# A change to a kernel

A Trainium2 kernel in Tile. Each change is traced through the code before it is run; then its result is given, and at the end why.

## The inputs

From the reference program:

~~~python
D_MODEL = 1024
BATCH = 1
SEQ = 256
DEPTH = 2
GRID_W = 64
CTX_LEN = 256
D_FF = 2816
CONV_WIDTH = 31
CONV_PAD = (CONV_WIDTH - 1) // 2
N_Q_HEADS = 16
N_KV_HEADS = 4
HEAD_DIM = 64
WINDOW = 128
BLOCK = 128
ROPE_BASE = 10000.0
NORM_EPS = 1e-6
N_MOD = 9
N_CONV_LAYERS = (DEPTH + 1) // 2
N_ATTN_LAYERS = DEPTH // 2
Q_DIM = N_Q_HEADS * HEAD_DIM
KV_DIM = N_KV_HEADS * HEAD_DIM
kernel_name = "hybrid_conv_swa_macaron_prefix_trunk"
_drawn_inputs = setup_inputs
def setup_inputs(seed: int = 0) -> dict:
    key = jax.random.key(seed)
    ks = jax.random.split(key, 32)
    f32 = jnp.float32
    def nrm(k, shape, s):
        return jax.random.normal(k, shape, f32) * s
    D, F = D_MODEL, D_FF
    NC, NA = N_CONV_LAYERS, N_ATTN_LAYERS
    return {
        "x": nrm(ks[0], (BATCH, SEQ, D), 1.0),
        "c": nrm(ks[1], (BATCH, D), 1.0),
        "ctx": nrm(ks[2], (BATCH, CTX_LEN, D), 1.0),
        "c_ctx": nrm(ks[3], (D,), 1.0),
        "norm_g": 1.0 + nrm(ks[4], (DEPTH, 3, D), 0.05),
        "ada_w": nrm(ks[5], (DEPTH, D, N_MOD * D), D ** -0.5),
        "ada_b": nrm(ks[6], (DEPTH, N_MOD * D), 0.02),
        "ffn1_wi": nrm(ks[7], (DEPTH, D, 2 * F), D ** -0.5),
        "ffn1_wo": nrm(ks[8], (DEPTH, F, D), F ** -0.5),
        "ffn2_wi": nrm(ks[9], (DEPTH, D, 2 * F), D ** -0.5),
        "ffn2_wo": nrm(ks[10], (DEPTH, F, D), F ** -0.5),
        "conv_pw1_w": nrm(ks[11], (NC, D, 2 * D), D ** -0.5),
        "conv_pw1_b": nrm(ks[12], (NC, 2 * D), 0.02),
        "conv_dw_w": nrm(ks[13], (NC, CONV_WIDTH, D), CONV_WIDTH ** -0.5),
        "conv_dw_b": nrm(ks[14], (NC, D), 0.02),
        "conv_ln_g": 1.0 + nrm(ks[15], (NC, D), 0.05),
        "conv_ln_b": nrm(ks[16], (NC, D), 0.02),
        "conv_pw2_w": nrm(ks[17], (NC, D, D), D ** -0.5),
        "conv_pw2_b": nrm(ks[18], (NC, D), 0.02),
        "attn_w_qkv": nrm(ks[19], (NA, D, Q_DIM + 2 * KV_DIM), D ** -0.5),
        "attn_w_o": nrm(ks[20], (NA, Q_DIM, D), Q_DIM ** -0.5),
        "attn_sink": nrm(ks[21], (NA, N_Q_HEADS), 1.0),
        "final_g": 1.0 + nrm(ks[22], (D,), 0.05),
    }
def setup_inputs(seed=0):
    import zlib
    import numpy as np
    out = dict(_drawn_inputs(seed))
    spreads = {}
    factors = {'conv_pw1_b': 8.0,
     'conv_dw_b': 5.915,
     'conv_ln_g': 2.692,
     'conv_ln_b': 7.995,
     'conv_pw2_b': 4.608,
     'attn_sink': 24.715}
    for name, (base, spread) in spreads.items():
        noise = np.random.default_rng([zlib.crc32(name.encode()), seed]).standard_normal(out[name].shape)
        drawn = base * np.exp(spread * noise) if base else spread * noise
        out[name] = __import__('jax').numpy.asarray(drawn.astype(out[name].dtype))
    for name, factor in factors.items():
        out[name] = (out[name] * factor).astype(out[name].dtype)
    return out
~~~

## The kernel

This version passes the check below. Parts that the changes do not touch are left out, as marked.

~~~python
from contextlib import ExitStack
from itertools import chain
import numpy as np
import concourse.bass as bass
import concourse.tile as tile
from concourse import mybir
from concourse.masks import make_identity
from concourse._compat import with_exitstack
F32 = mybir.dt.float32
F32R = mybir.dt.float32r
BF16 = mybir.dt.bfloat16
AF = mybir.ActivationFunctionType
ALU = mybir.AluOpType
P = 128
D = 1024
CT = D // P
T = 256
NFF = 22
GROUPS = ((0, 8), (8, 15), (15, 22))
CW = 31
UW = T + CW - 1
EPS = 1e-6
NEG = -1.0e30
HP = 400
LNF = (9, 3)
SEQ2 = ("A0 A1 A2 r A3 A4 B d0 A5 L a3 a0 A6 b3 b0 h a5 a2 a1 b5 L b2 b1 a4 a6 a7 b4 b6 A7 b7 h l1 l0 R1 v1 "
        "v1 v1 C1 C0 L v1 m1 v1 v1 v1 R1 R1 v1 v1 m0 v1 R1 v1 v1 v1 v1 R1 v1 P2 v1 v1 v1 v1 P3 v1 v1 v1 v1 v1 "
        "v1 v1 v1 v1 v1 R1 v1 v1 v1 v1 R1 v1 v1 h v1 v1 R1 E2 v1 v1 L v1 v1 v1 v1 v1 h v1 R1 v1 v1 L R1 v1 v1 "
        "R1 v1 v1 v1 h v1 L K v1 R1 v1 v1 v1 v1 v1 v1 v1 v1 D v1 v1 v1 h v1 R1 v1 v1 R1 v1 v1 v1 v1 v1 v1 v1 "
        "v1 E3 R1 v1 v1 v1 P4 L P5 v1 R1 E5 v1 S5 P6 v1 h v1 E4 P7 v1 v1 S4 T504 v1 v1 v1 L T504 T504 R1 v1 "
        "T504 v1 E6 h v1 R1 L R1 T504 v1 v1 v1 v1 v1 v1 v1 v1 v1 v1 v1 h v1 S6 v1 T504 v1 v1 v1 v1 v1 R1 T604 "
        "v1 R1 v1 T604 v1 L T504 v1 v1 v1 v1 v1 T604 v1 v1 v1 R1 E7 v1 T604 h L Q1 S7 h T604 T504 v1 v1 R1 "
        "T604 v1 T604 v1 v1 z3 v1 G5 d1 F502 L h T704 v1 v1 v1 T704 T604 v1 G6 T704 v1 v1 v1 T704 v1 L T704 "
        "v1 z3 v1 T704 v1 v1 T704 T704 v1 F602 v1 h z3 H70 F701 z3 v1 T404 R1 v1 v1 v1 v1 R1 s R1 z3 q v1 v1 "
        "R1 v1 z3 v1 v1 L v1 z3 v1 v1 v1 h v1 R1 v1 v1 T404 H71 M v1 W T404 v1 z3 v1 T404 v1 n0 n1 v1 R1 v1 "
        "v1 v1 o0 L n2 v1 v1 v1 o1 v1 z3 n3 v1 T404 v1 T404 o2 z3 v1 n5 o3 v1 v1 h v1 n4 z3 R1 o5 v1 T404 "
        "T404 n6 F712 v1 v1 v1 o4 v1 n7 o6 F412 o7 v1 z3 v1 v1")
SEQ3 = ("T406 U T401 T504 V I4 T503 J4 M0 M1 K0 M2 I5 T607 J5 K1 M3 K2 M4 I6 K3 T707 J6 M5 K4 M6 I7 K5 x008 J7 r M7 "
        "K6 K7 L0 x008 x104 B a0 a1 b0 a2 b1 a3 b2 x104 h0 a4 b3 a5 b4 x108 a6 b5 a7 b6 b7 e0 x208 E0 e1 L0 x208 E1 "
        "x308 h0 x308 E3 t0 A0 e2 L0 x402 A1 X0 x404 N0 E2 h0 x406 A2 X1 x404 N1 E4 C0 L0 x506 A3 X2 x505 N2 C1 h0 "
        "x505 A4 X3 x606 N3 E5 C2 x604 D0 O0 A5 X4 x606 N4 e6 C3 L0 A6 X5 x702 N5 E6 C4 h0 x703 D1 O1 A7 X6 x702 N6 "
        "C5 L0 x703 A8 X7 x703 N7 C6 h0 x703 D2 O2 A9 X8 W00 N8 e7 C7 A10 X9 W01 N9 E7 C8 W02 D3 O3 A11 X10 W10 N10 "
        "C9 L0 W11 A12 X11 W03 N11 C10 h0 W12 D4 O4 A13 X12 W04 N12 C11 f0 W13 A14 X13 W14 N13 C12 W20 D5 O5 A15 X14 "
        "W21 N14 C13 W22 X15 W05 N15 C14 W23 W24 D6 O6 W15 C15 W25 W06 W16 W26 D7 O7 L0 h0 W07 W17 W27 Z0 Z1 Z2 Z3 "
        "L0 Z4 Z5 y0 p0 p1 p2 p3 Z6 h0 y1 p4 p5 p6 Z7 p7 Q w7 R w5")
LP1 = range(8)
LPD = range(8)
KS, KP = 20, 5
LAG = 3
Q = (0, 1)
QP = range(6)
SEQ = ("c1 g00 g10 c1 g20 c2 g01 g11 g21 c1 w12 x00 y00 w1 x01 y01 w5 x10 q0 x11 y10 w2 y11 d0 q1 a0 w1 r0 d1 b0 "
       "s00 r1 V00 s10 V10 h0 u00 R0 R1 u10 w8 n00 a1 o00 n01 s20 b1 o01 V20 h1 n02 u20 m10 a2 o02 m11 b2 h2 s01 "
       "Z01 c1 m12 a3 m20 b3 h3 s11 z11 c2 f4 m21 m22 s21 z21 a4 m30 b4 h4 m31 m32 a5 m40 b5 h5 m41 m42 a6 m50 b6 "
       "h6 L4 m51 m52 a7 m60 b7 h7 m61 m62 m70 m71 m72")
NQ = 34
AH = (2, 2, 2, 3)
FIN = ((0, 0), (2, 0), (4, 0), (6, 0))
NFF0 = 3
PC = (5, 6, 7)
HALF = 4
PH = 2
CH = P // PH
TQ = T // PH
J = (CW - 2 + PH) // PH + 1
UQ = TQ + J - 1
UN = {2: 16, 4: 12}[PH]
NU = PH * J // UN
MS = {getattr(mybir.EngineType, e) for e in ("SP", "PE", "Pool", "Activation", "DVE")}
LAT = slice(0, T)
CTX = slice(T, 2 * T)
SL = (LAT, CTX)
O_ADAB = 0
O_NG = O_ADAB + 144
O_PW1B = O_NG + 48
O_DWW = O_PW1B + 16
O_DWB = O_DWW + CT * CW
O_LNG = O_DWB + 8
O_LNB = O_LNG + 8
O_PW2B = O_LNB + 8
O_FG = O_PW2B + 8
O_CC = O_FG + 8
O_DWBP = O_CC + 16
N_PAR = O_DWBP + len(PC) * PH
@with_exitstack
def trunk(ctx, tc, a, out):
    nc = tc.nc
    const = ctx.enter_context(tc.tile_pool(name="const", bufs=1))
    rawp = ctx.enter_context(tc.tile_pool(name="rawp", bufs=2))
    hip = ctx.enter_context(tc.tile_pool(name="hip", bufs=4))
    lop = ctx.enter_context(tc.tile_pool(name="lop", bufs=4))
    adap = ctx.enter_context(tc.tile_pool(name="adap", bufs=3))
    work = ctx.enter_context(tc.tile_pool(name="work", bufs=2))
    small = ctx.enter_context(tc.tile_pool(name="small", bufs=2))
    hp = ctx.enter_context(tc.tile_pool(name="hp", bufs=1))
    mp = ctx.enter_context(tc.tile_pool(name="mp", bufs=1))
    ps = ctx.enter_context(tc.tile_pool(name="ps", bufs=5, space=bass.MemoryType.PSUM))
    pv = ctx.enter_context(tc.tile_pool(name="pv", bufs=1, space=bass.MemoryType.PSUM))
    pn = ctx.enter_context(tc.tile_pool(name="pn", bufs=2, space=bass.MemoryType.PSUM))
    par = const.tile([P, N_PAR], F32, name="par")
    X = const.tile([P, CT, 2 * T], F32, name="X")
    HH = hp.tile([P, CT, 2 * T], F32R, name="HH")
    HL = hp.tile([P, CT, 2 * T], F32R, name="HL")
    HHf = HH.bitcast(F32)
    srow = const.tile([P, 2, D], F32, name="srow")
    junk = const.tile([P, D], BF16, name="junk")
    ident = const.tile([P, P], F32, name="ident")
    onesr = const.tile([P, P], F32R, name="onesr")
    ones = onesr.bitcast(F32)
    k1024 = const.tile([P, 1], F32, name="k1024")
    epsk = const.tile([P, 1], F32, name="epsk")
    nhalf = const.tile([P, 4], F32, name="nhalf")
    scol = const.tile([P, CT, 32], F32, name="scol")
    cols = [const.tile([P, 72, 2], F32, name=f"cols{l}") for l in range(2)]
    sink = const.tile([P, 16], F32, name="sink")
    sink8 = const.tile([P, 16], F32, name="sink8")
    nc.sync.dma_start(out=par, in_=a["par"])
    make_identity(nc, ident)
    nc.vector.memset(ones, 1.0)
    nc.vector.memset(k1024, 1.0 / D)
    nc.vector.memset(epsk, EPS / P)
    nc.vector.memset(nhalf, -0.5)
    nc.vector.memset(scol, 0.0)
    def pcol(off, i):
        return par[:, off + i:off + i + 1]
    stream = []
    got = []
    raws = []
    def by_kt(t):
        return t.rearrange("p (q z n) -> p z q n", q=2, z=2)
    def fetch(n):
        while len(raws) < min(n, len(stream)):
            ap, sz, eng = stream[len(raws)]
            raw = rawp.tile([P, 2048], F32, tag="raw", name="raw")
            nc.sync.dma_start(out=raw[:, :sz], in_=ap)
            raws.append(raw)
    def load_half(q):
        i = len(got) if q == 0 else len(got) - 1
        ap, sz, eng = stream[i]
        if q == 0:
            fetch(i + 1)
            got.append((hip.tile([P, 2048], F32R, tag="hi", name="hi"), lop.tile([P, 2048], F32R, tag="lo", name="lo")))
        raw, (hi, lo) = raws[i], got[i]
        h = sz // 2
        nc.scalar.activation(out=hi[:, q * h:(q + 1) * h], in_=raw[:, q * h:(q + 1) * h], func=AF.Copy)
        m = h if eng is nc.vector else h // 2
        for z in range(q * h, (q + 1) * h, m):
            eng.tensor_tensor(out=lo[:, z:z + m], in0=raw[:, z:z + m], in1=hi.bitcast(F32)[:, z:z + m], op=ALU.subtract)
        if q:
            raws[i] = None
            fetch(i + 2)
    def load(n):
        while len(got) < min(n, len(stream)):
            i = len(got)
            fetch(i + 1)
            ap, sz, eng = stream[i]
            raw = raws[i]
            raws[i] = None
            hi = hip.tile([P, 2048], F32R, tag="hi", name="hi")
            lo = lop.tile([P, 2048], F32R, tag="lo", name="lo")
            hf = hi.bitcast(F32)
            h = sz // (4 if i >= len(stream) - NQ else 2)
            m = h if eng is nc.vector else sz // 4
            for q in range(0, sz, h):
                w = h
                nc.scalar.activation(out=hi[:, q:q + w], in_=raw[:, q:q + w], func=AF.Copy)
                for z in range(q, q + w, m):
                    e = min(z + m, q + w)
                    eng.tensor_tensor(out=lo[:, z:e], in0=raw[:, z:e], in1=hf[:, z:e], op=ALU.subtract)
            got.append((hi, lo))
    used = [0]
    def block(ahead=2):
        i = used[0]
        used[0] += 1
        load(i + 1 + ahead)
        b = got[i]
        got[i] = None
        return b
    def add(aps, pool=()):
        for k, (ap, sz) in enumerate(aps):
            stream.append((ap, sz, nc.gpsimd if k in pool else nc.vector))
    def add_ffn(l, w, pool):
        aps = []
        for gi, (lo_, hi_) in enumerate(GROUPS):
            aps += [(a[f"wi{w}_{l}"][j], 2048) for j in range(lo_, hi_)]
            aps += [(a[f"wo{w}_{l}_{gi}"][cp], 2 * (hi_ - lo_) * P) for cp in range(4)]
        add(aps, pool)
    EDGE = (0, 1, 2, 30, 31, 32, 33)
    add_ffn(0, 1, tuple(range(4, 30, 2)) + EDGE[3:])
    add([(a["pw1"][i], 2048) for i in range(8)], LP1)
    add([(a["dwd"][k], UN * P) for k in range(NU * len(PC) + 2)], LPD)
    add([(a["pw2"][i], 2048) for i in range(4)], range(4))
    add_ffn(0, 2, range(34))
    add_ffn(1, 1, range(34))
    add([(a["qkv"][i], 2048) for i in range(6)], QP)
    add([(a["wo"][i], 2048) for i in range(4)], range(3))
    add_ffn(1, 2, EDGE[2:])
    def mm3(o, wh, wl, xh, xl, first, last):
        nc.tensor.matmul(o, wh, xh, start=first, stop=False)
        nc.tensor.matmul(o, wh, xl, start=False, stop=False)
        return nc.tensor.matmul(o, wl, xh, start=False, stop=last)
    def split(src, hi, lo, hif):
        i_ = nc.scalar.activation(out=hi, in_=src, func=AF.Copy)
        return i_, nc.vector.tensor_tensor(out=lo, in0=src, in1=hif, op=ALU.subtract)
    todo = [(0, t) for t in range(16, 72)] + [(1, t) for t in range(72)]
    LATONLY = set((1, t) for t in range(40, 72))
    done = [0]
    def ada(n):
        for _ in range(n):
            if done[0] >= len(todo):
                return
            l, t = todo[done[0]]
            done[0] += 1
            wt = adap.tile([P, D], F32, tag="adaw", name="adaw")
            nc.sync.dma_start(out=wt, in_=a[f"adaT{l}"][t])
            for s in range(1 if (l, t) in LATONLY else 2):
                nc.vector.tensor_tensor_reduce(
                    out=junk, in0=wt, in1=srow[:, s, :], scale=1.0, scalar=pcol(O_ADAB, 72 * l + t),
                    op0=ALU.mult, op1=ALU.add, accum_out=cols[l][:, t, s:s + 1])
    def ada_until(l, t):
        while done[0] < len(todo) and todo[done[0]] <= (l, t - 1):
            ada(1)
    accj = const.tile([P, 2 * T], F32, name="accj")
    acc = [accj[:, SL[s]] for s in range(2)]
    def accum(s, c, tail=False):
        if c == 0:
            nc.scalar.activation(out=acc[s], in_=X[:, c, SL[s]], func=AF.Square)
        else:
            sq = work.tile([P, T], F32, tag="sq", name="sq")
            nc.scalar.activation(out=sq, in_=X[:, c, SL[s]], func=AF.Square)
            if tail and c == CT - 1:
                return sq
            nc.vector.tensor_tensor(out=acc[s], in0=acc[s], in1=sq, op=ALU.add)
    def bcast(cl, dst):
        dg = small.tile([P, 2, P], F32, tag="dg", name="dg")
        for b in range(2):
            nc.vector.tensor_scalar(out=dg[:, b], in0=ident, scalar1=cl[:, b:b + 1], scalar2=None, op0=ALU.mult)
        return nc.tensor.matmul(dst[:, 0:2 * P], ones, dg.rearrange("p b k -> p (b k)"), start=True, stop=True)
    powed = [None]
    def rstd_root(s, sq=None):
        parts = [acc[s]] if sq is None else [acc[s], sq]
        pc = pn.tile([P, 512], F32, tag="pn", name="pn")
        for b in range(2):
            for k, z in enumerate(parts):
                nc.tensor.matmul(pc[:, b:b + 1], z[:, b * P:(b + 1) * P], k1024, start=k == 0, stop=k == len(parts) - 1)
        return root_of(pc)
    def root_of(pc):
        v = small.tile([P, 2], F32, tag="v", name="v")
        nc.vector.tensor_scalar(out=v, in0=pc[:, 0:2], scalar1=EPS, scalar2=None, op0=ALU.add)
        r = small.tile([P, 2], F32, tag="r", name="r")
        powed[0] = nc.gpsimd.tensor_tensor(out=r, in0=v, in1=nhalf[:, 0:2], op=ALU.pow)
        return r
    def rstd(s, sq=None, r=None):
        r = rstd_root(s, sq) if r is None else r
        R = pn.tile([P, 512], F32, tag="pn", name="pn")
        bcast(r, R)
        return R
    coef = {}
    def coefs(l, i):
        if (l, i) not in coef:
            ada_until(l, 24 * i + 16)
            A = small.tile([P, CT, 2], F32, tag="A", name="A")
            ns = 1 if (l, i) == (1, 2) else 2
            for s in range(ns):
                nc.vector.scalar_tensor_tensor(
                    out=A[:, :, s], in0=cols[l][:, 24 * i + 8:24 * i + 16, s], scalar=1.0,
                    in1=par[:, O_NG + 24 * l + 8 * i:O_NG + 24 * l + 8 * i + 8], op0=ALU.add, op1=ALU.mult)
            coef[l, i] = A
        return coef[l, i]
    def norm(s, l, i, r=None):
        coefs(l, i)
        with tc.high_priority(offset=HP):
            R = rstd(s) if r is None else r
            for c in range(CT):
                modulate(s, c, l, i, R[:, :T])
    def modulate_a(s, c, l, i, R, two=0):
        t2 = work.tile([P, T], F32, tag=("t2", "sq")[two * c % 2], name="t2")
        nc.vector.scalar_tensor_tensor(out=t2, in0=X[:, c, SL[s]], scalar=coef[l, i][:, c, s:s + 1], in1=R,
                                       op0=ALU.mult, op1=ALU.mult)
        sh = cols[l][:, 24 * i + c, s:s + 1]
        normed[1] = nc.scalar.activation(out=HH[:, c, SL[s]], in_=t2, func=AF.Identity, bias=sh, scale=1.0)
        return t2, sh
    def modulate_b(s, c, t2, sh):
        return nc.vector.scalar_tensor_tensor(out=HL[:, c, SL[s]], in0=t2, scalar=sh, in1=HHf[:, c, SL[s]],
                                              op0=ALU.add, op1=ALU.subtract)
    def modulate(s, c, l, i, R):
        normed[0] = modulate_b(s, c, *modulate_a(s, c, l, i, R))
    normed = [None, None]
    def hgate(l, i):
        ada_until(l, 24 * i + 24)
        g = small.tile([P, CT, 2], F32, tag="g", name="g")
        ns = 1 if (l, i) == (1, 2) else 2
        nc.vector.tensor_scalar(out=g[:, :, :ns], in0=cols[l][:, 24 * i + 16:24 * i + 24, :ns], scalar1=0.5,
                                scalar2=None, op0=ALU.mult)
        return g
    def residual(s, c, psrc, gate):
        return nc.vector.scalar_tensor_tensor(out=X[:, c, SL[s]], in0=psrc, scalar=gate, in1=X[:, c, SL[s]],
                                              op0=ALU.mult, op1=ALU.add)
    XG = []
    def ffn(l, i, streams, pre_ctx, mid, per_block, begun=None, later=None):
        w = 1 if i == 0 else 2
        both = slice(0, 2 * T) if len(streams) == 2 else LAT
        MH = mp.tile([P, CT, 2 * T], F32R, tag="mh", name="MH")
        ML = mp.tile([P, CT, 2 * T], F32R, tag="ml", name="ML")
        MHf = MH.bitcast(F32)
        order = [None]
        def ordered():
            k = AH[2 * l + i // 2]
            if order[0] is None:
                return block(ahead=k)
            fetch(used[0] + k + 1)
            with tc.issue_after(order[0].ins):
                return block(ahead=k)
        def paced():
            with tc.issue_after(order[0].ins):
                per_block()
        def glu(blk, kk, sl, inter):
            hi, lo = blk
            n = sl.stop - sl.start
            g = ps.tile([P, 512], F32, tag="ps", name="g")
            u = ps.tile([P, 512], F32, tag="ps", name="u")
            def one(dst, q, kt):
                o = (q * 8 + kt) * P
                mm3(dst[:, :n], hi[:, o:o + P], lo[:, o:o + P], HH[:, kt, sl], HL[:, kt, sl], kt == 0, kt == 7)
            if inter:
                for kt in range(CT):
                    one(g, 0, kt)
                    one(u, 1, kt)
            else:
                for kt in range(CT):
                    one(g, 0, kt)
                for kt in range(CT):
                    one(u, 1, kt)
            glu_end(g, u, kk, sl)
        def glu_end(g, u, kk, sl):
            n = sl.stop - sl.start
            sg = work.tile([P, 512], F32, tag="sg", name="sg")
            nc.scalar.activation(out=sg[:, :n], in_=g[:, :n], func=AF.Silu)
            mt = work.tile([P, 512], F32, tag="mt", name="mt")
            nc.vector.tensor_tensor(out=mt[:, :n], in0=sg[:, :n], in1=u[:, :n], op=ALU.mult)
            order[0] = split(mt[:, :n], MH[:, kk, sl], ML[:, kk, sl], MHf[:, kk, sl])[1]
        def outp(blk, n, cp, sl, gate, last):
            nonlocal fin
            hi, lo = blk
            w_ = sl.stop - sl.start
            for cc in range(2):
                c = 2 * cp + cc
                o_ = ps.tile([P, 512], F32, tag="ps", name="o")
                for kk in range(n):
                    o = (cc * n + kk) * P
                    mm3(o_[:, :w_], hi[:, o:o + P], lo[:, o:o + P], MH[:, kk, sl], ML[:, kk, sl], kk == 0, kk == n - 1)
                for s in streams:
                    if SL[s].start >= sl.start and SL[s].stop <= sl.stop:
                        order[0] = residual(s, c, o_[:, SL[s].start - sl.start:SL[s].stop - sl.start], gate[:, c, s:s + 1])
                        if last:
                            fin = accum(s, c, len(streams) == 1)
                            if len(streams) == 1:
                                if c % 4 == 0:
                                    XG.append(adap.tile([P, 4, T], F32, tag="adaw", name="XG"))
                                nc.scalar.activation(out=XG[c // 4][:, c % 4], in_=X[:, c, LAT], func=AF.Copy, scale=pcol(O_FG, c))
        gate = fin = None
        for gi, (j0, j1) in enumerate(GROUPS):
            j = j0
            if gi == 0 and begun:
                for k, (g, u) in enumerate(begun):
                    glu_end(g, u, k, both)
                j = j0 + len(begun)
                begun = g = u = None
            elif gi == 0:
                hb = [block(), block()]
                if len(streams) == 2:
                    for k in range(2):
                        glu(hb[k], k, LAT, k == 0)
                    pre_ctx()
                    for k in range(2):
                        glu(hb[k], k, CTX, k == 0)
                else:
                    for k in range(2):
                        glu(hb[k], k, LAT, k == 0)
                hb = None
                j = j0 + 2
            while j < j1:
                b = ordered()
                glu(b, j - j0, both, False)
                if j < j1 - 1 - (gi == 2):
                    paced()
                j += 1
            if gate is None:
                gate = hgate(l, i)
            last = gi == 2
            two = last and len(streams) == 2
            for cp in range(2 if two else 4):
                b = ordered()
                outp(b, j1 - j0, cp, both, gate, last)
                if not last:
                    paced()
# ... lines 397 to 408 left out
    R0 = work.tile([P, 2, T], F32, tag="mt", name="R0")
    sel = const.tile([P, 2], F32, name="sel")
    A0 = small.tile([P, CT, 2], F32, tag="A", name="A")
    coef[0, 0] = A0
    b1 = const.tile([P, CT], F32, name="b1")
    gu = [[pv.tile([P, 512], F32, tag="pv", name="gu") if 2 * k + q == 5 else ps.tile([P, 512], F32, tag="ps", name="gu")
           for q in range(2)] for k in range(NFF0)]
    chunks = []
    def warm(n):
        for _ in range(n):
            nc.tensor.matmul(gu[2][1][:, 0:P], ones, ident, start=True, stop=True)
    def load_chunk():
        j = len(chunks)
        if j in (0, 2, 6):
            big.append(mp.tile([P, 2, CT, 256], F32, tag=("mh", "ml", None, "mh")[j // 2], name="ch"))
        if j == 4:
            ch = [srow[:, q].rearrange("p (k n) -> p k n", n=256) for q in range(2)]
        elif j == 5:
            cr = rawp.tile([P, 2048], F32, tag="raw", name="chr")
# ... lines 428 to 437 left out
    def cols_a(c):
        pa = pn.tile([P, 512], F32, tag="pn", name="pa")
        for k in range(2):
            for q in range(4):
                kt = 2 * q + k
                nc.tensor.matmul(pa[32 * q:32 * q + 32, 0:256], scol[:, kt, :], chunks[c][kt // 4][:, kt % 4], start=k == 0,
                                 stop=k == 1)
        asb = work.tile([P, 512], F32, tag="sg", name="asb")
        nc.scalar.activation(out=asb[:, 0:256], in_=pa[:, 0:256], func=AF.Copy)
        asbs[c] = (pa, asb)
    def cols_b(c):
        pa, asb = asbs.pop(c)
        for b in range(2):
            nc.tensor.matmul(pa[:, 256 + 2 * b:258 + 2 * b], asb[:, b * P:(b + 1) * P], sel, start=True, stop=True)
        nc.vector.tensor_scalar(out=A0[:, c, :], in0=pa[:, 258:260], scalar1=b1[:, c:c + 1], scalar2=pcol(O_NG, c),
                                op0=ALU.add, op1=ALU.mult)
        nc.vector.tensor_scalar(out=cols[0][:, c, :], in0=pa[:, 256:258], scalar1=pcol(O_ADAB, c), scalar2=None, op0=ALU.add)
    def modulate2(c):
        t2 = [work.tile([P, T], F32, tag=g, name="t2") for g in ("t2", "sq")]
        sh = [cols[0][:, c, s:s + 1] for s in range(2)]
        for s in range(2):
            nc.vector.scalar_tensor_tensor(out=t2[s], in0=X[:, c, SL[s]], scalar=A0[:, c, s:s + 1], in1=gu[2][0][:, SL[s]] if c == 0 else R0[:, s],
                                           op0=ALU.mult, op1=ALU.mult)
        for s in range(2):
            nc.scalar.activation(out=HH[:, c, SL[s]], in_=t2[s], func=AF.Identity, bias=sh[s], scale=1.0)
            nc.vector.scalar_tensor_tensor(out=HL[:, c, SL[s]], in0=t2[s], scalar=sh[s], in1=HHf[:, c, SL[s]],
                                           op0=ALU.add, op1=ALU.subtract)
    def first_mm(c, k, z=(0, 3)):
        hi, lo = hb[k]
        for w, h in ((hi, HH), (hi, HL), (lo, HH))[z[0]:z[1]]:
            for q in range(2):
                o = (q * 8 + c) * P
                nc.tensor.matmul(gu[k][q], w[:, o:o + P], h[:, c, :], start=c == 0 and h is HH and w is hi,
                                 stop=c == 7 and w is lo)
    big, hb = [], []
    with tc.manual_schedule(engines=MS):
# ... lines 474 to 482 left out
        pc = pn.tile([P, 512], F32, tag="pn", name="pn")
        xx = [(hip, lop)[s].tile([P, CT, T], F32, tag=("hi", "lo")[s], name="xx") for s in range(2)]
        rs = [const.tile([P, 2], F32, name=f"r{s}") for s in range(2)]
        def squares(v):
            s, h = v // 10, v % 10
            z, c = xx[s], 4 * h
            xs = X[:, c:c + 4, SL[s]]
            nc.scalar.activation(out=z[:, c:c + 2], in_=xs[:, :2], func=AF.Square)
            nc.vector.tensor_tensor(out=z[:, c + 2:c + 4], in0=xs[:, 2:], in1=xs[:, 2:], op=ALU.mult)
            nc.vector.tensor_tensor(out=z[:, c:c + 2], in0=z[:, c:c + 2], in1=z[:, c + 2:c + 4], op=ALU.add)
        def sums(v):
            s, h = v // 10, v % 10
            z, c = xx[s], 4 * h
            for b in range(2):
                o = 4 * s + 2 * b + h
                if h == 0:
                    nc.tensor.matmul(pc[:, o:o + 1], ones, epsk, start=True, stop=False)
                for k in range(2):
                    nc.tensor.matmul(pc[:, o:o + 1], z[:, c + k, b * P:(b + 1) * P], k1024, start=k == 0 and h == 1, stop=k == 1)
        def root(s):
            r = rs[s]
            nc.vector.tensor_reduce(out=r, in_=pc[:, 4 * s:4 * s + 4].rearrange("p (b h) -> p b h", h=2),
                                    axis=mybir.AxisListType.X, op=ALU.add)
            nc.gpsimd.tensor_tensor(out=r, in0=r, in1=nhalf[:, 0:2], op=ALU.pow)
        dgs = []
        def diag(s):
            dgs.append(small.tile([P, 2, P], F32, tag="dg", name="dg"))
            nc.vector.tensor_tensor(out=dgs[s], in0=ident[:, None, :].to_broadcast([P, 2, P]),
                                    in1=rs[s][:, :, None].to_broadcast([P, 2, P]), op=ALU.mult)
        def spread(s):
            nc.tensor.matmul(gu[2][0][:, SL[s]], ones, dgs[s].rearrange("p b k -> p (b k)"), start=True, stop=True)
        def keep(s):
            nc.scalar.activation(out=R0[:, s], in_=gu[2][0][:, SL[s]], func=AF.Copy)
        def fetch0(v):
            i, z = v // 10, v % 10
            if z == 0:
                if i == 2:
                    raws.append([adap.tile([P, 2, 512], F32, tag="adaw", name="rawz") for _ in range(2)])
                else:
                    t = rawp.tile([P, 2048], F32, tag="raw", name="raw")
                    raws.append([by_kt(t)[:, q] for q in range(2)])
            nc.sync.dma_start(out=raws[i][z], in_=by_kt(stream[i][0])[:, z])
        def split0(k, v):
            i, z = v // 10, v % 10
            if z == 0 and k == "s":
                got.append((hip.tile([P, 2048], F32R, tag="hi", name="hi"), lop.tile([P, 2048], F32R, tag="lo", name="lo")))
# ... lines 529 to 555 left out
    Dt = mp.tile([P, CT, 2 * T], F32, tag="mh", name="Dt")
    U = mp.tile([P, CT, max(2 * UW, 2 * PH * UQ)], F32, tag="ml", name="U")
    UV = U[:, :, :2 * UW].rearrange("p c (s w) -> p c s w", s=2)
    UP = U[:, :, :2 * PH * UQ].rearrange("p c (h s w) -> p c h s w", h=PH, s=2)
# ... lines 560 to 562 left out
    SK = adap.tile([P, 2, 2 * T], F32, tag="adaw", name="SK")
    S1, K0 = SK[:, 0], SK[:, 1]
    def pw1_mm(cs, kts, sl, first=True):
        for kt in kts:
            for blk, u, g in cs:
                hi, lo = blk
                for q, dst in enumerate((u, g)):
                    o = (q * 8 + kt) * P
                    mm3(dst[:, :sl.stop - sl.start], hi[:, o:o + P], lo[:, o:o + P], HH[:, kt, sl], HL[:, kt, sl], kt == 0, kt == 7)
    def pw1_end(u, g, c, sl):
        n = sl.stop - sl.start
        sg = work.tile([P, 512], F32, tag="sg", name="sg")
# ... lines 575 to 591 left out
    def wk(c, k):
        return pcol(O_DWW, c * CW + k)
    def dview(c, a_, b_):
        return Dt[:, c, a_ * T:b_ * T].rearrange("p (s t) -> p s t", t=T)
    lag = []
    def stats(c, a_, b_):
        q = slice(a_ * T, b_ * T)
        d = Dt[:, c, q]
        if c == 0:
            nc.vector.tensor_copy(out=S1, in_=d)
            nc.scalar.activation(out=accj, in_=d, func=AF.Square)
            return
        nc.vector.tensor_tensor(out=S1[:, q], in0=S1[:, q], in1=d, op=ALU.add)
        sq = work.tile([P, 512], F32, tag="sg", name="sqj")
        nc.scalar.activation(out=sq[:, q], in_=d, func=AF.Square)
        lag.append([LAG, lambda: nc.vector.tensor_tensor(out=accj[:, q], in0=accj[:, q], in1=sq[:, q], op=ALU.add)])
    def step(n=1):
        for z in lag:
            z[0] -= n
        while lag and lag[0][0] <= 0:
            lag.pop(0)[1]()
    ended = set()
    def taps_v(c, a_, b_, ks=0):
        At = pv.tile([P, 512], F32, tag="pv", name="A").rearrange("p (s t) -> p s t", t=T)
        def src(k, z=slice(a_, b_)):
            return UV[:, c, z, k:k + T]
        def taps(k0, k1, z=slice(a_, b_)):
            for k in range(k0, k1):
                d = At[:, z]
                if k == 0:
                    nc.vector.tensor_scalar(out=d, in0=src(k, z), scalar1=wk(c, k), scalar2=None, op0=ALU.mult)
                else:
                    nc.vector.scalar_tensor_tensor(out=d, in0=src(k, z), scalar=wk(c, k), in1=d, op0=ALU.mult, op1=ALU.add)
                yield
# ... lines 626 to 638 left out
    def taps_p(c, a_, b_):
        def some(a_, b_, k0, k1):
            n = b_ - a_
            A_ = dview(c, a_, b_)
            if k0 == 1:
                nc.scalar.activation(out=A_, in_=UV[:, c, a_:b_, 0:T], func=AF.Identity, scale=wk(c, 0), bias=pcol(O_DWB, c))
            for k in range(k0, k1, 2):
                pr = adap.tile([P, 2, 2, T], F32, tag="adaw", name="pr")
                for q in range(2):
                    nc.scalar.activation(out=pr[:, q, :n], in_=UV[:, c, a_:b_, k + q:k + q + T], func=AF.Copy, scale=wk(c, k + q))
                for q in range(2):
                    nc.gpsimd.tensor_tensor(out=A_, in0=A_, in1=pr[:, q, :n], op=ALU.add)
                yield
# ... lines 652 to 658 left out
        def __init__(self):
            self.gens = []
        def pump(self, n):
            while n > 0 and self.gens:
                try:
                    next(self.gens[0])
                    n -= 1
                    if self is qv:
                        step()
                except StopIteration:
                    self.gens.pop(0)
    qv, qp = Queue(), Queue()
    UHL = []
    def upart(z, c):
        if c == HALF:
            return z[:, len(PC) * 2 * PH * UQ:][:, :UW]
        i = PC.index(c) * 2 * PH * UQ
        return z[:, i:i + 2 * PH * UQ].rearrange("p (h s w) -> p h s w", h=PH, s=2)
    def split_u(c):
        if not UHL:
            UHL.append(hip.tile([P, 2048], F32R, tag="hi", name="UH"))
            UHL.append(lop.tile([P, 2048], F32R, tag="lo", name="UL"))
        split(UV[:, HALF, 1] if c == HALF else UP[:, c], upart(UHL[0], c), upart(UHL[1], c), upart(UHL[0].bitcast(F32), c))
    def taps_t(c):
        o_ = ps.tile([P, 512], F32, tag="ps", name="o")
# ... lines 684 to 701 left out
    def spread(c, half=None):
        for s in range(2) if half is None else (half,):
            for h in range(PH):
                d = Dt[h * CH:(h + 1) * CH, c, s * T:(s + 1) * T].rearrange("p (t q) -> p t q", q=PH)
                for p in range(PH):
                    r = slice(p * CH, (p + 1) * CH)
                    b = O_DWBP + PC.index(c) * PH + h
                    nc.scalar.activation(out=d[:, :, p], in_=gone[c][r, h, s], func=AF.Identity, bias=par[r, b:b + 1], scale=1.0)
    def centre(c, a_, b_):
        q = slice(a_ * T, b_ * T)
        if c == HALF:
            nc.vector.scalar_tensor_tensor(out=Dt[:, c, q], in0=gone[c].rearrange("p h s t -> p (h s t)")[:, :T],
                                           scalar=pcol(O_DWB, c), in1=K0[:, q], op0=ALU.add, op1=ALU.subtract)
        else:
            nc.vector.tensor_tensor(out=Dt[:, c, q], in0=Dt[:, c, q], in1=K0[:, q], op=ALU.subtract)
        stats(c, a_, b_)
    def ln_stat(s):
        pc = pn.tile([P, 512], F32, tag="pn", name="pn")
        for z, o in ((S1[:, SL[s]], 0), (acc[s], 2)):
            for b in range(2):
                nc.tensor.matmul(pc[:, o + b:o + b + 1], z[:, b * P:(b + 1) * P], k1024, start=True, stop=True)
        return pc
    def ln_root(pc):
        m = small.tile([P, 2], F32, tag="mr", name="m")
        nc.vector.tensor_copy(out=m, in_=pc[:, 0:2])
        v = small.tile([P, 2], F32, tag="v", name="v")
        nc.vector.tensor_tensor(out=v, in0=m, in1=m, op=ALU.mult)
        nc.vector.scalar_tensor_tensor(out=v, in0=pc[:, 2:4], scalar=EPS, in1=v, op0=ALU.add, op1=ALU.subtract)
        r = small.tile([P, 2], F32, tag="r", name="r")
        nc.gpsimd.tensor_tensor(out=r, in0=v, in1=nhalf[:, 0:2], op=ALU.pow)
        return m, r
    def ln_scale(s, c, R):
        t2 = work.tile([P, T], F32, tag="t2", name="t2")
        nc.vector.tensor_tensor(out=t2, in0=Dt[:, c, SL[s]], in1=R[:, T:], op=ALU.subtract)
        nc.vector.tensor_tensor(out=t2, in0=t2, in1=R[:, :T], op=ALU.mult)
        y = work.tile([P, T], F32, tag="sq", name="sq")
        nc.scalar.activation(out=y, in_=t2, func=AF.Silu, scale=pcol(O_LNG, c), bias=pcol(O_LNB, c))
        nc.scalar.activation(out=HH[:, c, SL[s]], in_=y, func=AF.Copy)
        return y
    def ln_low(s, c, y):
        nc.vector.tensor_tensor(out=HL[:, c, SL[s]], in0=y, in1=HHf[:, c, SL[s]], op=ALU.subtract)
    def ln(s):
        with tc.high_priority(offset=HP):
            m, r = ln_root(ln_stat(s))
            R = pn.tile([P, 512], F32, tag="pn", name="pn")
            bcast(m, R[:, T:])
            bcast(r, R)
            for c in range(CT):
                ln_low(s, c, ln_scale(s, c, R))
    def proj(blk, cp, s, gate, bias):
        hi, lo = blk
        for cc in range(2):
            c = 2 * cp + cc
            o_ = ps.tile([P, 512], F32, tag="ps", name="o")
# ... lines 756 to 760 left out
            else:
                y = work.tile([P, 512], F32, tag="mt", name="y")[:, :T]
# ... lines 763 to 769 left out
    def new_ug():
        return [ps.tile([P, 512], F32, tag="ps", name="ug") for _ in range(2)]
    def take():
        i = used[0]
        used[0] += 1
        b = got[i]
        got[i] = None
        return b
    load(used[0] + 2)
    with tc.manual_schedule(engines=MS):
        st = {}
        both = slice(0, 2 * T)
        def put(k, *v):
            st[k] = v[0] if len(v) == 1 else v
        def begin(c, sl):
            st["g", c] = [take() if sl != CTX else st.pop(("w", c)), *new_ug()]
            if sl == LAT:
                st["w", c] = st["g", c][0]
        def lat(k):
            if k == 0:
                for c in range(2):
                    begin(c, LAT)
            pw1_mm([st["g", c] for c in range(2)], (k,), LAT)
        def ctx_(c):
            begin(c, CTX)
            pw1_mm([st["g", c]], range(8), CTX)
        def full(c):
            begin(c, both)
            pw1_mm([st["g", c]], range(8), both)
        def end(c, sl):
            _, u, g = st.pop(("g", c))
            pw1_end(u, g, c, sl)
        def spot():
            R = st["R"] = pn.tile([P, 512], F32, tag="pn", name="pn")
            bcast(st.pop("r"), R)
        def ready(f, z):
            dummy = small.tile([P, 1], F32, tag="es", name="pre")
            nc.scalar.activation(out=dummy, in_=z, func=f)
        def shift():
            while 0 not in ended:
                qv.pump(1)
            pk = pn.tile([P, 512], F32, tag="pn", name="pn")
            nc.tensor.matmul(pk, ones, Dt[:, 0, :], start=True, stop=True)
            nc.scalar.activation(out=K0, in_=pk, func=AF.Copy, scale=1.0 / P)
        def first_stats():
            nc.vector.tensor_tensor(out=Dt[:, 0, :], in0=Dt[:, 0, :], in1=K0, op=ALU.subtract)
            stats(0, 0, 2)
        def tap(c, n):
            gen = st.setdefault(("t", c), taps_t(c))
            for _ in range(n):
                next(gen, None)
        def closed():
            qv.pump(99)
            step(9)
        def root():
            st["m"], st["r"] = ln_root(st.pop("pc"))
            st["R"] = pn.tile([P, 512], F32, tag="pn", name="pn")
# ... lines 827 to 858 left out
    def left_mm(c):
        o_ = rest[c] = ps.tile([P, 512], F32, tag="ps", name="o")
        (hi, lo), n = left["b"][c // 2 - 2], left["n"]
        for kk in range(n):
            o = (c % 2 * n + kk) * P
            mm3(o_[:, :T], hi[:, o:o + P], lo[:, o:o + P], left["H"][:, kk, CTX], left["L"][:, kk, CTX], kk == 0, kk == n - 1)
            yield
    def left_square(c):
        residual(1, c, rest.pop(c)[:, :T], left["g"][:, c, 1:2])
        rest["sq", c] = work.tile([P, T], F32, tag="sq", name="sq")
        nc.scalar.activation(out=rest["sq", c], in_=X[:, c, CTX], func=AF.Square)
    def left_sum(c):
        zs = [rest.pop(("sq", c))]
        if c == 4:
            rest["pc"] = pn.tile([P, 512], F32, tag="pn", name="pn")
            zs[:0] = [acc[1]]
        for k, z in enumerate(zs):
            for b in range(2):
                nc.tensor.matmul(rest["pc"][:, b:b + 1], z[:, b * P:(b + 1) * P], k1024, start=c == 4 and k + b == 0, stop=c == 7 and b == 1)
    msk = srow[:, 1, :].rearrange("p (b k) -> p b k", b=2)
    cs = work.tile([P, 512], F32, tag="sg", name="cs")
# ... lines 880 to 886 left out
    def two(z):
        return z.rearrange("p (q t) -> p q t", q=2)
    def qkv_bank(k):
        QH, QL = qk
        QHf = QH.bitcast(F32)
        if k in (1, 3):
            z = slice(0, T) if k == 1 else slice(T, 512)
            return [v[:, 2048:3072].rearrange("p (q t) -> p q t", q=2)[:, :, z] for v in (QH, QL, QHf)]
        o = {0: 0, 2: 512, 6: 1024, 7: 1536}[k]
        return [two(v[:, o:o + 512]) for v in (QH, QL, QHf)]
    kv, qk = {}, []
    def keep_room():
        left.clear()
        qk.extend(mp.tile([P, 3072], F32R, tag=g, name="Q" + g[1].upper()) for g in ("mh", "ml"))
    def qkv_mm(k):
# ... lines 902 to 907 left out
        hi, lo = blk
        bank = banks[k] = (ps if k < 3 else pn).tile([P, 512], F32, tag="ps" if k < 3 else "pn", name="o")
# ... lines 910 to 924 left out
    def pump(v):
        k, n = v // 100, v % 100
        if k not in gens:
            gens[k] = qkv_mm(k)
        for _ in range(n):
            next(gens[k])
    def turn(k):
        b = banks[k]
        nc.vector.stream_shuffle(out=turned, in_=b, mask=[j ^ 16 for j in range(32)])
        nc.gpsimd.tensor_tensor(out=two(turned), in0=two(turned), in1=sin2, op=ALU.mult)
        nc.vector.tensor_tensor(out=two(b), in0=two(b), in1=cos2, op=ALU.mult)
    def keep_qkv(k):
        if not qk:
            keep_room()
        b = banks.pop(k)
        next(gens.pop(k), None)
        if k in (0, 1, 2, 6, 7):
            nc.vector.tensor_tensor(out=b, in0=b, in1=turned, op=ALU.add)
        if k in (4, 5):
            nc.vector.tensor_copy(out=X[:, 2 * (k - 4):2 * (k - 3), CTX], in_=two(b))
        else:
            split(two(b), *qkv_bank(k))
    homes = []
    for _ in range(3):
        z = adap.tile([P, 2, 520], F32, tag="adaw", name="S")
        homes.append([z[:, h, :513] for h in range(2)])
    homes.append([work.tile([P, 536], F32, tag="mt", name="S")[:, :513] for _ in range(2)])
    soft, PT, acc_wo = {}, {}, {}
    def scores(i):
        t, qb = i // 2, i % 2
        j = t // 4
        sc = [ps.tile([P, 512], F32, tag="ps", name="sc") for _ in range(2)]
        q0, k0 = t * T + qb * P, 2048 + 512 * j
        QH, QL = qk
# ... lines 959 to 962 left out
        mx = small.tile([P, 2], F32, tag="mx", name="mx")
# ... lines 964 to 968 left out
        nb = small.tile([P, 2], F32, tag="nb", name="nb")
        nc.vector.tensor_scalar(out=nb, in0=mx, scalar1=-0.125, scalar2=None, op0=ALU.mult)
        soft[i] = nb
    def exps(i):
        nb = soft.pop(i)
        den = small.tile([P, 2], F32, tag="den", name="den")
        for h in range(2):
            z = homes[i % 4][h]
            nc.scalar.activation(out=z, in_=z, func=AF.Exp, scale=0.125, bias=nb[:, h:h + 1], accum_out=den[:, h:h + 1])
        nc.vector.reciprocal(out=den, in_=den)
        soft[i] = den
    def shares(i):
        den = soft.pop(i)
        for h in range(2):
            z = homes[i % 4][h][:, :512]
            nc.gpsimd.tensor_scalar(out=z, in0=z, scalar1=den[:, h:h + 1], scalar2=0.0, op0=ALU.mult, op1=ALU.add)
    def shares_t(i):
        t, qb = i // 2, i % 2
        if t % 2 not in PT:
            PT[t % 2] = (hip, lop)[t % 2].tile([P, 4, 512], F32, tag=("hi", "lo")[t % 2], name="PT")
        for h in range(2):
            pt = ps.tile([P, 512], F32, tag="ps", name="pt")
# ... lines 991 to 998 left out
    ov = pv.tile([P, 2, T], F32, tag="pv", name="ov")
    def values(t):
        p_ = PT[t % 2] if t < 6 else PT.pop(t % 2)
        for kb in range(4):
            v0 = T + t // 4 * P
            for h in range(2):
                nc.tensor.matmul(ov[64 * h:64 * h + 64, t % 2], X[:, kb, v0 + 64 * h:v0 + 64 * h + 64], p_[:, kb, h * T:(h + 1) * T],
                                 start=kb == 0, stop=kb == 3)
    def keep_values(t):
        split(ov[:, t % 2], HH[:, t, CTX], HL[:, t, CTX], HHf[:, t, CTX])
    def out_last(cc):
        if cc == 0:
            acc_wo[3] = take(), ps.tile([P, 512], F32, tag="ps", name="o")
        (hi, lo), o_ = acc_wo[3]
        for t in range(CT):
            o = (cc * 8 + t) * P
            mm3(o_[:, cc * T:(cc + 1) * T], hi[:, o:o + P], lo[:, o:o + P], HH[:, t, CTX], HL[:, t, CTX], t == 0, t == 7)
    def out_mm(cp, t):
        if t == 0:
            acc_wo[cp] = (take(), (pn if cp < 2 else ps).tile([P, 512], F32, tag="pn" if cp < 2 else "ps", name="o"))
        (hi, lo), o_ = acc_wo[cp]
        for cc in range(2):
            o = (cc * 8 + t) * P
            mm3(o_[:, cc * T:(cc + 1) * T], hi[:, o:o + P], lo[:, o:o + P], HH[:, t, CTX], HL[:, t, CTX], t == 0 and cc == 0, t == 7 and cc == 1)
    sqs = []
    def out_end(c):
        o_ = acc_wo[c // 2][1] if c % 2 == 0 else acc_wo.pop(c // 2)[1]
        residual(0, c, o_[:, c % 2 * T:(c % 2 + 1) * T], g2[:, c, 0:1])
        if c < 4:
            if c == 2:
                st["sg"] = work.tile([P, 512], F32, tag="sg", name="sq")
            z = (turned if c < 2 else st["sg"])[:, c % 2 * T:(c % 2 + 1) * T]
        else:
            z = work.tile([P, T], F32, tag=("t2", "sq")[c % 2], name="sq")
        nc.scalar.activation(out=z, in_=X[:, c, LAT], func=AF.Square)
        sqs[c:c] = [z]
    def out_sum(c):
        if c == 0:
            sqs.append(pn.tile([P, 512], F32, tag="pn", name="pn"))
        for b in range(2):
            nc.tensor.matmul(sqs[-1][:, b:b + 1], sqs[c][:, b * P:(b + 1) * P], k1024, start=c + b == 0, stop=c + b == CT)
    def out_spread():
        st["R"] = pn.tile([P, 512], F32, tag="pn", name="pn")
        bcast(st["root"], st["R"])
    def busy(n):
        for _ in range(n):
            nc.tensor.matmul(ov[:, 0, 0:P], ones, ident, start=True, stop=True)
    def take():
        i = used[0]
        used[0] += 1
        b = got[i]
        got[i] = None
        return b
    with tc.manual_schedule(engines=MS):
        st = {}
        def spot():
            st["R"] = pn.tile([P, 512], F32, tag="pn", name="pn")
            bcast(st.pop("r"), st["R"])
        def mod_a(c):
            st["a", c] = modulate_a(1, c, 1, 1, st["R"][:, :T], 1)
            if c == CT - 1:
                st.pop("R")
        def exp_table():
            dummy = small.tile([P, 1], F32, tag="g", name="pre")
            nc.scalar.activation(out=dummy, in_=ones[:, 0:1], func=AF.Exp)
        def lat_spread():
            st["RL"] = pn.tile([P, 512], F32, tag="pn", name="pn")
            bcast(st.pop("rl"), st["RL"])
        def mod_lat(c):
            st["l", c] = modulate_a(0, c, 1, 1, st["RL"][:, :T])
            if c == CT - 1:
                st.pop("RL")
        def left_pump(v):
            c, n = v // 100, v % 100
            gen = rest.setdefault(("mm", c), left_mm(c))
            for _ in range(n):
                next(gen)
# ... lines 1076 to 1092 left out
    R = rstd(0, sq)
# ... lines 1094 to 1098 left out
def _cols(v):
    return np.asarray(v).reshape(-1, P).T
def _lhs(w, tiles):
    k = w.shape[0] // P
    w = w.reshape(k, P, -1, P)[:, :, tiles]
    return w.transpose(1, 2, 0, 3).reshape(P, -1)
def _rope_consts():
# ... lines 1106 to 1111 left out
    C = np.zeros((64, T), np.float32)
    S = np.zeros((64, T), np.float32)
# ... lines 1114 to 1119 left out
def _consts():
    i = np.arange(P)[:, None, None] + P * np.arange(2)[None, :, None]
    j = np.arange(512)[None, None, :]
    m = np.where((j < T) & (np.abs(i - j) > 128), np.float32(NEG), np.float32(0)).astype(np.float32)
    C, S = _rope_consts()
    return np.concatenate([m.reshape(P, 1024), C, S], axis=1).astype(np.float32)
def _arrays(i):
# ... lines 1127 to 1133 left out
    bp = np.tile(i["conv_dw_b"][0].reshape(CT, PH, CH)[list(PC)].reshape(-1, 1, CH), (1, PH, 1)).reshape(-1, P).T
# ... lines 1135 to 1139 left out
    for l in range(2):
        a[f"adaT{l}"] = i["ada_w"][l].T.reshape(72, P, D)
        for w in (1, 2):
            wi = i[f"ffn{w}_wi"][l].reshape(CT, P, 2, NFF, P)
            a[f"wi{w}_{l}"] = wi.transpose(3, 1, 2, 0, 4).reshape(NFF, P, 2048)
            wo = i[f"ffn{w}_wo"][l]
            for g, (j0, j1) in enumerate(GROUPS):
                a[f"wo{w}_{l}_{g}"] = np.stack([_lhs(wo[j0 * P:j1 * P], [2 * q, 2 * q + 1]) for q in range(4)])
    a["pw1"] = np.stack([_lhs(i["conv_pw1_w"][0], [c, 8 + c]) for c in range(8)])
    dwd = np.zeros((len(PC), PH, J, PH, CH, PH, CH), np.float32)
# ... lines 1150 to 1169 left out
    a["qkv"] = np.stack(blocks)
    wo = i["attn_w_o"][0].reshape(16, 64, D)[heads].reshape(D, D)
    a["wo"] = np.stack([_lhs(wo, [2 * q, 2 * q + 1]) for q in range(4)])
    a["sink"] = i["attn_sink"][0][heads].reshape(1, 16)
    a["cst"] = _consts()
    return {k: np.ascontiguousarray(v) for k, v in a.items()}
def _build(nc, arrays):
    aps = {k: nc.dram_tensor(f"in_{k}", v.shape, mybir.dt.from_np(v.dtype), kind="ExternalInput").ap()
           for k, v in arrays.items()}
    out = nc.dram_tensor("out_0", (P, CT, T), F32, kind="ExternalOutput").ap()
    with tile.TileContext(nc, schedule_with_timeline_sim=True) as tc:
        trunk(tc, aps, out)
def kernel(**inputs):
    import concourse.bacc as _bacc
    from concourse.bass_utils import run_bass_kernel_spmd as _run
    arrays = _arrays(inputs)
    nc = _bacc.Bacc("TRN2", target_bir_lowering=False, num_devices=1)
    _build(nc, arrays)
    r = _run(nc, [{f"in_{k}": v for k, v in arrays.items()}], core_ids=[0])
    o = np.asarray(r.results[0]["out_0"])
    return np.ascontiguousarray(o.transpose(2, 1, 0).reshape(1, T, D))
~~~

## The check

Each version is built for the chip and then run in the instruction-level simulator with its race detector on. The run must end, and the outputs must be finite and agree with the reference within bounds. A version can fail by a data race, a semaphore race, a deadlock, NaN or inf, wrong values, a read of memory that it has not written, or a refusal by the build. The simulator fills memory that was never written with NaN and refuses most reads of bytes that still belong to an earlier tile. Tile gives a tile its slot at its first write; tiles of one tag take their slots in the order in which the code first writes them, while other ready work may be reordered; a deadlock over slots is found when the kernel is built.

## Change 1, to the kernel above

~~~diff
--- before.py
+++ after.py
@@ -40,9 +40,9 @@
         "x308 h0 x308 E3 t0 A0 e2 L0 x402 A1 X0 x404 N0 E2 h0 x406 A2 X1 x404 N1 E4 C0 L0 x506 A3 X2 x505 N2 C1 h0 "
         "x505 A4 X3 x606 N3 E5 C2 x604 D0 O0 A5 X4 x606 N4 e6 C3 L0 A6 X5 x702 N5 E6 C4 h0 x703 D1 O1 A7 X6 x702 N6 "
         "C5 L0 x703 A8 X7 x703 N7 C6 h0 x703 D2 O2 A9 X8 W00 N8 e7 C7 A10 X9 W01 N9 E7 C8 W02 D3 O3 A11 X10 W10 N10 "
-        "C9 L0 W11 A12 X11 W03 N11 C10 h0 W12 D4 O4 A13 X12 W04 N12 C11 f0 W13 A14 X13 W14 N13 C12 W20 D5 O5 A15 X14 "
-        "W21 N14 C13 W22 X15 W05 N15 C14 W23 W24 D6 O6 W15 C15 W25 W06 W16 W26 D7 O7 L0 h0 W07 W17 W27 Z0 Z1 Z2 Z3 "
-        "L0 Z4 Z5 y0 p0 p1 p2 p3 Z6 h0 y1 p4 p5 p6 Z7 p7 Q w7 R w5")
+        "C9 L0 W11 A12 X11 W03 N11 C10 h0 W12 D4 O4 A13 X12 W04 N12 C11 L0 W13 A14 X13 W14 N13 C12 W20 D5 O5 A15 X14 "
+        "W21 N14 C13 h0 W22 X15 W05 N15 C14 W23 W24 D6 O6 W15 C15 W25 W06 W16 W26 D7 O7 W07 W17 W27 Z0 Z1 Z2 Z3 L0 "
+        "Z4 Z5 y0 p0 p1 p2 p3 Z6 h0 y1 p4 p5 p6 Z7 p7 Q w7 R w5")
 LP1 = range(8)
 LPD = range(8)
 KS, KP = 20, 5
@@ -193,7 +193,7 @@
     add_ffn(0, 2, range(34))
     add_ffn(1, 1, range(34))
     add([(a["qkv"][i], 2048) for i in range(6)], QP)
-    add([(a["wo"][i], 2048) for i in range(4)], range(3))
+    add([(a["wo"][i], 2048) for i in range(4)], range(4))
     add_ffn(1, 2, EDGE[2:])
     def mm3(o, wh, wl, xh, xl, first, last):
         nc.tensor.matmul(o, wh, xh, start=first, stop=False)
~~~

### Trace

1. Hunk by hunk.
 - SEQ3, first part: the token after `C11` changes from `f0` to `L0`; an `h0` is inserted after `C13`; the pair `L0 h0` after `D7 O7` goes. This touches tags `raw`, `hi` and `lo`.
 - Stream: `add([(a["wo"][i], 2048) ...], range(3))` becomes `range(4)`, so the low half of wo block 3 is subtracted on gpsimd instead of vector.

2. Which function does each token run? The dispatch of SEQ3 is left out. The printed helpers and token ranges fit this reading: `L0`/`h0` are `load_half(0)`/`load_half(1)`, A `scores`, X `exps`, N `shares`, C `shares_t`, D `values`, O `keep_values`, Wct `out_mm(c, t)`, Z `out_end`, y `out_last`, p `out_sum`. A0..A15, D0..D7 and W00..W27 match the index ranges of those functions. `f0` is presumably a fetch only; its effect is not needed below.

3. Which stream block does the moved `L0` load? Nine `L0` and nine `h0` stand in the old SEQ3. The order of blocks is six qkv, four wo, then ffn2. `W20` calls `take()` for wo2, and the last pair finished before it is `C9 L0 ... C10 h0`. `y0` calls `out_last(0)`, which takes wo3. Old pairs therefore read: `C3`/`C4` wo0, `C5`/`C6` wo1, `C9`/`C10` wo2, `D7 O7 L0 h0` wo3, `Z3 L0 ... h0` first ffn2 block. Could the passing code run one block further ahead, with wo3 at `C9`? That would need a fifth `hi` slot even there, as step 4 counts, so it is ruled out. The moved pair is wo3, and the pair count stays nine and nine.

4. Who holds the `hi` slots at the moved `L0`? `hip` has `bufs=4`; every user has tag `hi`.
 - PT[0]: `if t % 2 not in PT: PT[t % 2] = (hip, lop)[t % 2].tile(...)`. It is made once at t=0 and serves t=0, 2, 4, 6; the last reader is `values(6)`, token `D6`, where `PT.pop` runs.
 - wo0: `acc_wo[0]`, read by `W00` through `W07`. At `C11`, only W00..W04 have been issued.
 - wo1: read through `W17`.
 - wo2: loaded at `C9`/`C10`, read from `W20` through `W27`.
 That is four tiles in four slots. The new hi tile of wo3 is a fifth. `lop` has the same count: PT[1] until `D7`, plus wo0, wo1, wo2.

5. When can a slot be freed? The earliest `hi` release is after `D6`; `W07`, `W17` and `W27` all stand behind `D7 O7`. In the old order the `L0` stood after `D7 O7`, when both PT tiles had seen their last read, so the load could proceed there. In the new order `L0` stands before `X13`, `C12`, `C13` and `D6`.

6. Does the wait close a cycle? `load_half(0)` issues `nc.scalar.activation(out=hi[:, q * h:(q + 1) * h], ...)`, the first write of the tile, so it needs the slot. Next on the scalar engine in code order is `X13`: `nc.scalar.activation(out=z, in_=z, func=AF.Exp, ...)` of `exps(13)`. Activation is among the engines of the manual schedule (step 7) and keeps the order written, so `X13` cannot pass the blocked write. `X13` feeds `N13` (`shares`), then `C13` (`shares_t`, transposing into PT[0], t=6; body partly left out), then `D6`, whose matmuls read `p_[:, kb, h * T:(h + 1) * T]` with h=0..1 and kb=0..3. Position i=13 is qb=1 of t=6, so `D6` needs it. The loop is: hi write waits for PT[0]'s release; release waits for `D6`; `D6` waits for `C13`; `C13` waits for `X13`; `X13` waits behind the hi write.

7. Might the scheduler move the write later? The block is `with tc.manual_schedule(engines=MS)`, and MS includes Activation, PE, Pool, DVE and SP, so the order written is the order issued. Might wo0's release come first instead? `W05`, `W06`, `W07` are on PE; `W07` is written after `D6` and `D7`, and PE is in MS too, so it keeps that order. No way out there.

8. The other places. `raw` has two slots and `load_half` runs `fetch(i + 1)`, so wo3's raw data is no obstacle. Moving the subtraction to gpsimd is legal: raw, hi and lo are all SBUF. It would also wait for a `lo` slot that PT[1] holds until `D7`, a second hold of the same kind. `y0` would still find wo3 in `got`.

9. Weighing: the slot cycle at `C11 L0` holds on every order the manual schedule allows, and precedes any question of values. The left-out dispatch is the only uncertainty, and its letters agree with the printed functions. The forecast is a deadlock over the `hi` slots, found as the kernel is built.

Verdict before the run: it deadlocks (chance of passing: 4 in 100).

### Result

The version deadlocked.

~~~text
DeadlockException: Deadlock detected!
Tile hi_11564 (needed by I-11566, InstActivation from kernel.py::145) is waiting for a slot of tag 'hi' (without tag= or offset=, a tile's tag is its name) of pool 'hip' (bufs=4); all of that tag's slots are held by PT_10887, hi_11122, hi_11233, hi_11454.
Tile raw_11855 (needed by I-11856, InstDMACopy from kernel.py::135) is waiting for a slot of tag 'raw' (without tag= or offset=, a tile's tag is its name) of pool 'rawp' (bufs=2); all of that tag's slots are held by raw_11507, raw_11673.
Tile adaw_12247 (needed by I-12248, InstDMACopy from kernel.py::215) is waiting for a slot of tag 'adaw' (without tag= or offset=, a tile's tag is its name) of pool 'adap' (bufs=3); all of that tag's slots are held by S_10325, S_10326, adaw_12176.
If the tiles on a line above must be live at the same time, raise bufs= for their tag or give some of them another tag.
  line 1187, in kernel: _build(nc, arrays)
  line 1180, in _build: with tile.TileContext(nc, schedule_with_timeline_sim=True) as tc:
~~~

## Why change 1 failed

Another version passed the same check. Against the failing version:

~~~diff
--- before.py
+++ after.py
@@ -40,9 +40,9 @@
         "x308 h0 x308 E3 t0 A0 e2 L0 x402 A1 X0 x404 N0 E2 h0 x406 A2 X1 x404 N1 E4 C0 L0 x506 A3 X2 x505 N2 C1 h0 "
         "x505 A4 X3 x606 N3 E5 C2 x604 D0 O0 A5 X4 x606 N4 e6 C3 L0 A6 X5 x702 N5 E6 C4 h0 x703 D1 O1 A7 X6 x702 N6 "
         "C5 L0 x703 A8 X7 x703 N7 C6 h0 x703 D2 O2 A9 X8 W00 N8 e7 C7 A10 X9 W01 N9 E7 C8 W02 D3 O3 A11 X10 W10 N10 "
-        "C9 L0 W11 A12 X11 W03 N11 C10 h0 W12 D4 O4 A13 X12 W04 N12 C11 L0 W13 A14 X13 W14 N13 C12 W20 D5 O5 A15 X14 "
-        "W21 N14 C13 h0 W22 X15 W05 N15 C14 W23 W24 D6 O6 W15 C15 W25 W06 W16 W26 D7 O7 W07 W17 W27 Z0 Z1 Z2 Z3 L0 "
-        "Z4 Z5 y0 p0 p1 p2 p3 Z6 h0 y1 p4 p5 p6 Z7 p7 Q w7 R w5")
+        "C9 L0 W11 A12 X11 W03 N11 C10 h0 W12 D4 O4 A13 X12 W04 N12 C11 f0 W13 A14 X13 W14 N13 C12 W20 D5 O5 A15 X14 "
+        "W21 N14 C13 W22 X15 W05 N15 C14 W23 W24 D6 O6 W15 C15 W25 W06 W16 D7 O7 L0 W26 W07 W17 W27 h0 Z0 Z1 Z2 Z3 "
+        "Z4 y0 Z5 p0 p1 p2 p3 p4 Z6 L0 y1 p5 p6 Z7 p7 Q h0 w7 R w5")
 LP1 = range(8)
 LPD = range(8)
 KS, KP = 20, 5
@@ -193,7 +193,7 @@
     add_ffn(0, 2, range(34))
     add_ffn(1, 1, range(34))
     add([(a["qkv"][i], 2048) for i in range(6)], QP)
-    add([(a["wo"][i], 2048) for i in range(4)], range(4))
+    add([(a["wo"][i], 2048) for i in range(4)], range(3))
     add_ffn(1, 2, EDGE[2:])
     def mm3(o, wh, wl, xh, xl, first, last):
         nc.tensor.matmul(o, wh, xh, start=first, stop=False)
~~~

The rule comes from the message: a tile's first write waits until one of its tag's slots is free, and pool 'hip' has bufs=4 for tag 'hi'. The moved `L0` after `C11` makes I-11566, the InstActivation in `load_half`, the first write of wo block 3's hi tile, hi_11564.

The message says the four slots are held by PT_10887, hi_11122, hi_11233 and hi_11454. The code fits these to PT[0] and the hi tiles of wo 0, 1 and 2. PT[0] is last read at `D6`; the wo tiles are last read at `W07`, `W17` and `W27`. All four reads stand later in SEQ3.

The closing path is likely, since the message names holders and not the cycle. The block is manually scheduled, so `X13` queues on Activation behind the blocked write. `D6` needs `C13`, which needs `X13` through `N13`. PT[0] is then never released, and the later matmuls stay behind on PE. The raw and adaw lines are likely knock-on waits.

Hunk 1 cures it. It puts `f0` back after `C11`, and `L0` follows `D7 O7`, where PT[0] has had its last read: three wo tiles plus the new one make four. The next `L0` stands after `Z6`, past `W07`, `W17` and `W27`.

On a chip. The build stops while the instructions are being ordered, so no program exists and nothing reaches a chip.

The trace in hindsight. Steps 4 to 6 decided it: the four holders recount to PT[0], wo0, wo1 and wo2, as the message prints them, and `X13` stands behind the blocked write. The nine `L0` and nine `h0` recount, and wo3 is the eighth pair.

Step 2 rests on the left-out dispatch, with `f0` a guess; step 6 leans on the partly left-out `shares_t`, and on the partly left-out `scores` for `X13` being next on Activation, so step 9 says too much in calling the dispatch the only uncertainty. The message settles that an activation of `load_half` wants a fifth hi slot.

Step 8's second hold, PT[1] in `lop` until `D7`, is not in the message (not run). The passing version does not have it, because its `L0` follows `D7`.

To carry over. When a load token moves earlier in a manually scheduled sequence, list the tiles holding its tag's slots at the new place. Then check that one of the slots is free there, or that at least one holder's last use does not depend on the new first write, nor on an instruction queued behind it or behind an instruction that waits for it, on any engine.
